# A change to a kernel

A Trainium2 kernel in raw Bass. Each change is traced through the code before it is run; then its result is given, and at the end why.

## The inputs

From the reference program:

~~~python
D_MODEL = 1024
BATCH = 1
SEQ = 1024
DEPTH = 1
MIX_WIDTH = D_MODEL
PLE_DIM = 256
DA_WIDTH = MIX_WIDTH // 2
DA_HEADS = 4
DA_V_DIM = DA_WIDTH // DA_HEADS
DA_HEAD_DIM = DA_V_DIM // 2
ROT_DIM = DA_HEAD_DIM // 4
ROPE_THETA = 500000.0
Q_BLOCK = 128
HG_WIDTH = MIX_WIDTH - DA_WIDTH
HG_HEADS = 4
HG_KEY_DIM = HG_WIDTH // HG_HEADS
HG_VAL_DIM = HG_WIDTH // HG_HEADS
CHUNK = 64
D_FF = 2816
CONV_WIDTH = 3
EPS = 1e-6
IN_SPLIT_SIZES = (
    DA_HEADS * 2 * DA_HEAD_DIM,
    DA_HEADS * 2 * DA_HEAD_DIM,
    DA_HEADS * DA_V_DIM,
    HG_HEADS * HG_KEY_DIM,
    HG_HEADS * HG_KEY_DIM,
    HG_HEADS * HG_KEY_DIM,
    HG_HEADS * HG_VAL_DIM,
    HG_HEADS * HG_VAL_DIM,
)
IN_COLS = sum(IN_SPLIT_SIZES)
IN_SPLIT_POINTS = tuple(int(c) for c in np.cumsum(IN_SPLIT_SIZES)[:-1])
HEAD_DIM = 64
CONV_HEADS = 4
ATTN_HEADS = 8
SGU_HEADS = 4
CONV_W = CONV_HEADS * HEAD_DIM
ATTN_W = ATTN_HEADS * HEAD_DIM
SGU_W = SGU_HEADS * HEAD_DIM
D_MIX = CONV_W + ATTN_W + SGU_W
def setup_inputs(seed=0):
    out = dict(first_inputs(seed))
    for name, value in second_inputs(seed + 1).items():
        if name != "x":
            out[name + "_2"] = value
    return out
def setup_inputs(seed=0):
    import zlib
    import numpy as np
    out = dict(_drawn_inputs(seed))
    spreads = {}
    factors = {'lam_q1': 64.0,
     'hg_lb_gamma': 3.104,
     'ffn_conv_b': 5.149,
     'norm_ple_g': 6.537,
     'q_norm_g_2': 5.144,
     'k_norm_g_2': 7.132,
     'sgu_norm_g_2': 6.376,
     'sgu_b_2': 4.696,
     'norm3_g_2': 36.358}
    for name, (base, spread) in spreads.items():
        noise = np.random.default_rng([zlib.crc32(name.encode()), seed]).standard_normal(out[name].shape)
        drawn = base * np.exp(spread * noise) if base else spread * noise
        out[name] = jnp.asarray(drawn.astype(out[name].dtype))
    for name, factor in factors.items():
        out[name] = (out[name] * factor).astype(out[name].dtype)
    return out
~~~

## The kernel

This version passes the check below. Parts that the changes do not touch are left out, as marked.

~~~python
import itertools
from contextlib import ExitStack
import numpy as np
import concourse.bass as bass
from concourse import mybir
F32 = mybir.dt.float32
F32R = mybir.dt.float32r
I32 = mybir.dt.int32
ALU = mybir.AluOpType
ACT = mybir.ActivationFunctionType
AX_X = mybir.AxisListType.X
P = 128
T = 1024
HALF = 512
KT = 8
FT = 22
# ... lines 17 to 19 left out
HEADS = 4
# ... lines 21 to 72 left out
Q_MIX, Q_FFN, Q_PLE, Q_1, Q_2, Q_3 = range(0, 6 * KT, KT)
H_MIX, H_PLE, H_1, H_3 = range(0, 4 * KT, KT)
E_A22, E_S1, E_S3, E_A11, E_S2, E_A12, E_S4 = range(7)
B_OF = ("T4", "T1", "T3", "B11", "T2", "B21", "B22")
BANK = (0, 1, 2, 3, 4, 3, 4)
BANK_FIRST = (0, 4, 1, 6, 5, 6, 5)
COMB = {"T4": 0, "T1": 1, "T3": 2, "T2": 3}
KORD = (0, 4, 1, 5, 2, 6, 3, 7)
KFIN = (4, 5, 6, 7, 0, 1, 2, 3)
DORD = (E_A22, E_A11, E_S1, E_A12, E_S3, E_S2, E_S4)
SUMS = (E_S1, E_S3, E_S2, E_S4)
HIDDEN = ("T4", "T1", "T3", "T2", "B11", "B21", "B22")
KPAIR = KT // 2
SQ_POOL = (0, 6)
# ... lines 87 to 89 left out
T_ALL = 15
# ... lines 91 to 93 left out
        self.turn, self.n_pairs = turn, n_pairs
# ... lines 95 to 112 left out
        self.before = [max([m for m in range(n) if self.slot[m] == self.slot[n]], default=None)
                       for n in range(self.entries)]
# ... lines 115 to 182 left out
FF1 = Plan(0, FT, (2, 2, 2, 2, 3), None, ((0, (1, 3, 0, 2)), (4, (3, 2, 0, 1)), (19, (1, 2, 0, 3)), (26, (1, 2, 3, 0))))
# ... lines 184 to 235 left out
def bass_two_blocks(nc, io):
    ctx = ExitStack()
    with ctx:
        def at(name, cols, off, dt=F32, parts=P):
            shape = [parts, *cols] if isinstance(cols, tuple) else [parts, cols]
            return nc.alloc_sbuf_tensor_at(name, shape, dt, offset=SBUF_BASE + off)
        def sem(name):
            return ctx.enter_context(nc.semaphore(name))
        KB = 1024
# ... lines 245 to 254 left out
        TMP = 188 * KB
        pad_a = at("pad_a", (2, 1032), TMP)
        sq = at("sq", (2, 1032), TMP)
        c_buf = at("c_buf", T, TMP + 8256)
        ss = at("ss", T, TMP + 8256 + 4096)
# ... lines 260 to 354 left out
        class Operands:
# ... lines 356 to 370 left out
            def block(self, name, j, low):
                if name == "B11":
                    return self.first[j][low][:, :]
                if name in ("B21", "B22"):
                    c = HALF * (name == "B22")
                    return self.lower[j][low][:, c:c + HALF]
                return self.comb[j][low][:, COMB[name], :]
# ... lines 378 to 380 left out
        of1 = Operands("fa", ((0, 8, 32, 36, 40, 42), (120, 24, 64, 44, 84, 86), (48, 104, 16, 92, 20, 22),
                              (56, 96, 76, 68, 72, 74)), (112, 116), ((24, 48), (0, 8), (56, 16)), (-7, 32),
                       ((80, 82, 88, 90), (40, 42, 44, 46)), (84,))
        of2 = Operands("fb", ((0, 8, 16, 20, 24, 26), (28, 36, 44, 48, 52, 54), (56, 96, 72, 76, 64, 66),
                              (104, 120, 80, 84, 68, 70)), (88, 92), ((28, 36), (0, 8), (56, 44)), (-7, 16),
                       ((88, 90, 92, 94),), ())
        def last_sum(q):
# ... lines 388 to 393 stand in the diff
        pad = at("pad", 1032, TMP)
        def entry_square(n):
            return sq[:, 0, 0:T] if n == 2 else of1.square[(0, 1, 0, 0, 1, 0, 1, 0)[n]][:, :]
# ... lines 397 to 400 left out
        ps = ctx.enter_context(nc.psum_tensor("ps", [P, 8, HALF], F32))
        def banks(a, n=2):
            return ps[:, a:a + n, :].rearrange("p a b -> p (a b)")
        gate_row, conv, upper = banks(5), banks(5), ps[:, 7, :]
        x_back = nc.dram_tensor("x_back", (P, KT, T), F32, kind="Internal").ap()
        qk_factors = nc.dram_tensor("qk_factors", (HEADS - 1, 4, 4, T // 4), F32, kind="Internal").ap()
        hidden = [nc.dram_tensor(f"hidden{ff.turn}", (ff.n_mids, P, 7, HALF), F32, kind="Internal").ap()
                  for ff in (FF1, FF2)]
# ... lines 409 to 414 left out
        w_split = sem("w_split")
# ... lines 416 to 422 left out
        sq_ready = sem("sq_ready")
        ss_ready = sem("ss_ready")
# ... lines 425 to 510 left out
        t_stage = sem("t_stage")
        t_hi = sem("t_hi")
        t_lo = sem("t_lo")
# ... lines 514 to 545 left out
        e_out = sem("e_out")
        block = ctx.enter_context(nc.Block())
        @block.sync
        def _(sp_):
# ... lines 550 to 613 left out
            def weights(name, u0, n, cols=(T, T), first=0, skip=0):
                src = io[name]
# ... lines 616 to 658 left out
            def load_down(ff, of, name, m, i):
# ... lines 660 to 681 left out
                src = io[name][2 * m + i % 2, :, i // 2 * HALF:(i // 2 + 1) * HALF]
# ... lines 683 to 690 left out
            def load_block(ff, of, n):
# ... lines 692 to 700 left out
                src = hidden[ff.turn][ms[0]:ms[-1] + 1, :, HIDDEN.index(B_OF[DORD[at_]]), :]
                sp_.dma_start(of.wait_[n % 2][:, 0:len(ms), :], src.rearrange("m p t -> p m t")
                              ).then_inc(block_in[n % 2], 16)
            def load_emb(ff, name, v, h):
# ... lines 705 to 711 left out
                elif h:
                    sp_.wait_ge(e_lo, ff.entry(ff.n_pairs - 1, E_A22) + 1)
                    sp_.wait_ge(s_ready, ff.sum_no["pair", ff.n_pairs - 1, E_S1])
                else:
                    sp_.wait_ge(e_lo, ff.entry(ff.n_pairs - 1, E_S3) + 1)
                sp_.dma_start(quarter[2 + h], io[name][v, :, h * HALF:(h + 1) * HALF]
                              ).then_inc(quarter_in[2 + h], 16)
            def load_p(ff, name, k):
                sp_.wait_ge(f_full, ff.done(ff.n_pairs - 1, E_S1))
# ... lines 721 to 762 left out
            def spread_qk_factors(p):
# ... lines 764 to 767 left out
                for t in range(2):
                    for hh in range(2):
                        src = qk_factors[p - 1, :, 2 * t + hh, :].rearrange("(o r) c -> o r c", o=1)
                        sp_.dma_start(spread_qk[64 * hh:64 * hh + 64, t, :].rearrange("p (r c) -> p r c", r=4),
                                      src.to_broadcast([64, 4, T // 4])).then_inc(qk_fac_in, 16)
# ... lines 773 to 783 left out
        def _(pool):
# ... lines 785 to 826 left out
            def sums_of_squares(q, k):
                pool.wait_ge(sq_ready, q + k + 1)
                if k:
# ... lines 830 to 836 stand in the diff
                    pool.wait_ge(w_hi_done, u + 1)
                    nc.gpsimd.tensor_tensor(w_lo[:, s, 0:cols], w_raw[:, s, 0:cols],
                                            w_hi[:, s, 0:cols].bitcast(F32), ALU.subtract).then_inc(w_split, 1)
                    if ff.turn == 0 and u == u0 + 1:
                        low(ff, ff.entry(0, E_A22), quarter[3])
                    if u0 + 2 <= u < u0 + 2 + SQ_POOL[ff.turn]:
                        sums_of_squares(q, u - u0 - 2)
            def low(ff, e, src):
                r = ff.place(e)
                pool.wait_ge(e_hi_done, e + 1)
                nc.gpsimd.tensor_tensor(ring(w_lo, r), src, ring(w_hi, r).bitcast(F32),
                                        ALU.subtract).then_inc(e_lo, 1)
            def feed_forward(ff, of, u0):
# ... lines 850 to 860 left out
                for q in range(ff.n_pairs):
# ... lines 862 to 866 left out
                    elif ff.turn:
                        pool.wait_ge(e_lo, FF1.down_entry(FF1.groups[-1][0], E_S4) + 1)
# ... lines 869 to 872 left out
                    if q == 0 and ff.turn:
                        pool.wait_ge(t_stage, STAGES + 3)
# ... lines 875 to 880 left out
                    if q == 0:
                        pool.wait_ge(t_stage, STAGES * (ff.turn + 1))
# ... lines 883 to 893 left out
                def down_low(m, i):
                    jj = ff.depth_of[m]
                    src = {E_A22: of.raw[jj][3], E_S3: of.raw[jj][2], E_A11: of.raw[jj][0],
                           E_A12: of.raw[jj][1]}.get(i, of.sums[jj][:, :])
                    low(ff, ff.down_entry(m, i), src)
                def combine(m, i):
                    jj = ff.depth_of[m]
                    total, (q0, q1, q2, q3) = of.sums[jj][:, :], of.raw[jj]
                    if i == E_S1:
# ... lines 903 to 907 left out
                        elif jj == 0:
                            pool.wait_ge(e_lo, ff.entry(ff.n_pairs - 1, E_S4) + 1)
                        tt(total, q2, q3, ALU.add).then_inc(s_ready, 1)
                    elif i == E_S3:
                        loaded(("down", m), 0)
                        pool.wait_ge(s_ready, ff.sum_no["down", m, E_S1])
                        tt(q2, q0, q2, ALU.subtract).then_inc(s_ready, 1)
                    elif i == E_S2:
                        pool.wait_ge(e_lo, ff.down_entry(m, E_S1) + 1)
                        tt(total, total, q0, ALU.subtract).then_inc(s_ready, 1)
                    else:
                        loaded(("down", m), 1)
                        pool.wait_ge(e_lo, ff.down_entry(m, E_S2) + 1)
                        tt(total, total, q1, ALU.subtract).then_inc(s_ready, 1)
# ... lines 922 to 947 left out
        def _(pe):
# ... lines 949 to 966 left out
            def gemm_half(u, hf, s, hi, lo, nk, wait_k=None, first=0, end=None):
# ... lines 968 to 1030 left out
            def row_sums(*sources, first=0, more=False):
                for n, src in enumerate(sources):
                    ends = n + 1 == len(sources)
                    for half, ones in enumerate((lower_rows, upper_rows)):
                        for r in range(4):
                            c = 2 * r + half
                            last = mm(ps[32 * r:32 * r + 32, 7, first:first + P], ones, src[:, c * P:(c + 1) * P],
                                      start=half == 0 and n == 0, stop=half == 1 and ends and not more,
                                      skip_group_check=True)
                if more:
                    for r in range(4):
                        last = mm(ps[32 * r:32 * r + 32, 7, first:first + P], guard[:, 32 * r:32 * r + 32],
                                  ident[:, :], start=False, stop=True, skip_group_check=True)
                last.then_inc(st_sum, 1)
# ... lines 1045 to 1071 left out
            def product(ff, of, q, i):
# ... lines 1073 to 1078 left out
                elif q:
                    if q == 1 and i in (2, 3):
                        pe.wait_ge(rstd_ready, 5 if ff.turn else 2)
# ... lines 1082 to 1087 stand in the diff
                i = DORD[at_]
                n = 7 * g + at_
                ms = ff.groups[g]
                pe.wait_ge(block_lo, ff.block0 + n + 1)
                if n == 0:
                    pe.wait_ge(hid_ready, 22 + 2 * ff.n_pairs if ff.turn else ff.n_pairs)
                elif n == 1:
                    pe.wait_ge(e_out, 2 * KT * ff.turn + KT)
                    pe.wait_ge(f_read, 7 * (ff.pair0 + ff.n_pairs))
# ... lines 1097 to 1114 left out
            def embed(ff, v):
                n = ff.pair0 + ff.n_pairs - 1
                for h in range(2):
                    r = ff.place(ff.emb_entry(v, h))
                    pe.wait_ge(e_lo, ff.emb_entry(v, h) + 1)
                    for t in range(2):
                        for hf in range(2):
                            e = KT * v + 4 * h + 2 * t + hf
                            if e >= 4 and v == 0:
                                pe.wait_ge(e_out, 2 * KT * ff.turn + e - 3)
                            elif v == 0:
                                pe.wait_ge(f_read, 7 * n + (5 if e < 3 else 6))
                            elif e >= KT + 3:
                                pe.wait_ge(e_out, 2 * KT * ff.turn + e - 2)
# ... lines 1129 to 1144 left out
            def feed_forward(ff, of, u_last, n_stat, ss_count):
                t0 = T_ALL * ff.turn
                for first, end in ((0, 2), (2, 3)):
                    for i in range(4):
# ... lines 1149 to 1152 left out
                        for j in range(first, end):
                            pe.wait_ge(t_lo, t0 + T_USED[j])
                            product_step(ff, of, 0, i, j, BANK_FIRST[i], j == 0, False, False)
                for i in LAST:
                    pe.wait_ge(t_lo, t0 + T_LAST[i])
# ... lines 1158 to 1171 stand in the diff
                        product(ff, of, q, i)
                        if q == 1 and i == 0:
# ... lines 1174 to 1180 left out
            for k in range(KT + 2):
# ... lines 1182 to 1188 left out
                if k == KT:
                    pe.wait_ge(param_in, 32)
                    pe.wait_ge(ss_ready, KT)
# ... lines 1192 to 1356 left out
            row_sums(hkd_flat)
# ... lines 1358 to 1367 left out
            for u in range(U_OUTH + 1, U_OUTH + KT):
                for hf in range(2):
                    for k in range(HEADS):
# ... lines 1371 to 1387 stand in the diff
                    gemm_loop(u0, KT, a_hi, a_lo, KT, first=1)
                    return
# ... lines 1390 to 1396 left out
            embedding(N_PLE, Q_PLE, H_PLE, U_PLE, 0)
# ... lines 1398 to 1401 left out
            def second_unit(hf, first, end):
# ... lines 1403 to 1411 left out
            pe.wait_ge(ss_ready, Q_1 + KT)
# ... lines 1413 to 1560 left out
        def _(dve):
            tt = nc.vector.tensor_tensor
            ts = nc.vector.tensor_scalar
            stt = nc.vector.scalar_tensor_tensor
            steps = [0]
            def step(ins):
                ins.then_inc(dve_step, 1)
                steps[0] += 1
                dve.wait_ge(dve_step, steps[0])
# ... lines 1570 to 1651 left out
            def first_sum(k):
                dve.wait_ge(sq_ready, k + 1)
                if k:
                    dve.wait_ge(ss_ready, k)
                tt(ss[:, :], ss[:, :], sq[:, k % 2, 0:T], ALU.add).then_inc(ss_ready, 1)
# ... lines 1657 to 1677 left out
            def row_max(h, qt, m):
# ... lines 1679 to 1683 left out
                ts(rows[:, m, 1:2], rows[:, m, 0:1], -0.125, None, ALU.mult).then_inc(max_ready, 1)
# ... lines 1685 to 1710 left out
            def low(h, t, m):
                dve.wait_ge(qk_high, 4 * h + 2 * (1 - t) + m + 1)
                r, o = slice(64 * m, 64 * m + 64), slice(64 * (1 - m), 64 * (1 - m) + 64)
                hi = (dkk if t else dqs)[h % 2][m][r, :].bitcast(F32)
                ins = tt(dkl[h % 2][r, :] if t else dqs[h % 2][m][o, :], dq[h % 2][r, t, :], hi, ALU.subtract)
                if m:
                    ins.then_inc(qk_low, 1)
# ... lines 1718 to 1728 left out
            for h in range(HEADS):
# ... lines 1730 to 1735 left out
                for qt in range(KT):
# ... lines 1737 to 1748 left out
                    if h + 1 < HEADS:
# ... lines 1750 to 1754 left out
                        elif qt == 4:
                            for part in range(3):
                                rotate(h + 1, 0, part)
                        elif qt == 5:
# ... lines 1759 to 1770 stand in the diff
            def hg_norm(h, bank=None):
                if bank is None:
# ... lines 1773 to 1775 left out
                step(stt(mix[:, HEADS + h, :], mix[:, HEADS + h, :], col("hgn"),
                         spread_g[:, :] if bank is None else banks(bank), ALU.mult, ALU.mult))
# ... lines 1778 to 1792 left out
            for h in range(HEADS):
# ... lines 1794 to 1804 left out
                def decay_pairs(l):
                    src, first = decays(l)
# ... lines 1807 to 1852 left out
                def decay(l, g):
                    hs, n = 1 << l, HALF >> (l + 1)
                    src, first = decays(l)
# ... lines 1856 to 1924 left out
            def add_to_x(u, k, old=None, bank=0):
                for hf in range(2):
                    c = slice(hf * HALF, (hf + 1) * HALF)
# ... lines 1928 to 1946 stand in the diff
                step(stt(t1, a[:, 0:HALF], gk, t3, ALU.mult, ALU.subtract))
                step(stt(t2, b[:, HALF:T], g4, t1, ALU.mult, ALU.add))
                step(stt(t3, b[:, HALF:T], g4, t3, ALU.mult, ALU.subtract))
                stt(t4, b[:, 0:HALF], g4, t2, ALU.mult, ALU.subtract).then_inc(t_stage, 1)
            def lows(of, which, jj, gain):
                k = jj
                t0 = T_ALL * which + 3 * jj
# ... lines 1954 to 1960 stand in the diff
                dve.wait_ge(t_hi, t0 + 1)
                stt(of.first[jj][1][:, :], x[:, k, 0:HALF], col(gain, k), of.first[jj][0][:, :].bitcast(F32),
                    ALU.mult, ALU.subtract).then_inc(t_lo, 1)
                if jj == KPAIR - 1:
                    for name, high in (("T3", 5), ("T4", 6), ("T2", 6)):
                        one(name, high)
# ... lines 1967 to 1972 stand in the diff
            def lower_low(of, which, jj, gain):
                k4 = jj + KPAIR
# ... lines 1975 to 2001 stand in the diff
                    step(stt(x[:, k, :], x[:, k, :], col("final", k), rstd[:, :], ALU.mult, ALU.mult))
                nc.vector.memset(ss[:, :], 0.0).then_inc(ss_zero, 1)
                dve.wait_ge(xf_ready, 2)
                scaled(KORD[0])
                for n in range(KT):
                    add_to_x(u0 + n, KORD[n], bank=2 if n in (1, KT - 1) else 0)
                    if n < 5:
                        scaled(KORD[n + 1])
                    elif n == 5:
                        scaled(KORD[6])
                        scaled(KORD[7])
                    dve.wait_ge(acc_free, half_no(u0 + n, 1))
                    if n in (2, 4):
                        lows(of, 1, n // 2 - 1, gain)
                    elif n in (1, 3):
                        staged(of, n // 2, gain)
                    elif n == 5:
                        dve.wait_ge(b_free, 1)
                        staged(of, 2, gain)
                        lows(of, 1, 2, gain)
                staged(of, 3, gain)
# ... lines 2023 to 2029 stand in the diff
                    n = ff.added(g, at_, c)
                    row, hf = {E_S1: (c + KPAIR, 1), E_A12: (c, 0), E_S4: (c, 1)}.get(i, (c + KPAIR, 0))
# ... lines 2032 to 2040 left out
            def block_low(ff, of, n):
                g = n // 7
                if g < len(ff.groups):
                    d = len(ff.groups[g])
                    hi, lo = of.ring[n % 3]
                    dve.wait_ge(block_hi, ff.block0 + n + 1)
                    tt(lo[:, 0:d, :], of.wait_[n % 2][:, 0:d, :], hi[:, 0:d, :].bitcast(F32),
                       ALU.subtract).then_inc(block_lo, 1)
            x11, x12 = x[:, 0:KPAIR, 0:HALF], x[:, 0:KPAIR, HALF:T]
            x21, x22 = x[:, KPAIR:KT, 0:HALF], x[:, KPAIR:KT, HALF:T]
# ... lines 2051 to 2053 left out
            def downs(ff, of, h, gain):
                def low(k):
                    dve.wait_ge(h_hi, h + KFIN.index(k) + 1)
# ... lines 2057 to 2063 stand in the diff
                            for j in range(2):
                                r = slice(2 * j, 2 * j + 2)
                                dve.wait_ge(x_add, ff.added(g, 5, 2 * j + 1))
# ... lines 2067 to 2072 left out
                        block_low(ff, of, 7 * g + at_ + 3)
                low(4)
                low(5)
                dve.wait_ge(x_add, ff.add_end)
                add_up(1)
                low(6)
# ... lines 2079 to 2083 left out
                for n in range(KPAIR + 1, KT):
                    add_up(n)
            def hidden_sums(m):
                b11, b12, b21, b22 = (hbuf[:, n // 2, n % 2 * HALF:(n % 2 + 1) * HALF] for n in range(4))
                t4, t1, t3, t2 = (hcomb[:, n, :] for n in range(4))
                if m:
                    dve.wait_ge(hid_out, 48 * m)
                step(tt(t1, b11, b12, ALU.subtract))
                step(tt(t2, b22, t1, ALU.add))
                step(tt(t3, b22, b12, ALU.subtract))
                tt(t4, b21, t2, ALU.subtract).then_inc(hid_comb, 1)
            def lower_row(ff, q, between, first, second):
                n = 7 * (ff.pair0 + q)
                bk = BANK if q else BANK_FIRST
                dve.wait_ge(p1_out, ff.pair0 + q + 1)
# ... lines 2099 to 2105 stand in the diff
                tt(first, ps[:, bk[E_A22], :], between, ALU.add).then_inc(f_read, 1)
                tt(second, between, ps[:, bk[E_S1], :], ALU.subtract).then_inc(f_read, 1)
                tt(uv[:, 1, :], uv[:, 0, :], ps[:, bk[E_S1], :], ALU.subtract).then_inc(f_read, 1)
                dve.wait_ge(f_read, n + 5)
            for n in range(KT):
                k = KORD[n]
                dve.wait_ge(acc_free, half_no(U_OUT + n, 1))
# ... lines 2113 to 2125 stand in the diff
            def gated_tile(q):
                n = 7 * q
                bk = BANK if q else BANK_FIRST
                gate = pad[:, 1:T + 1]
                left, right = pad[:, 1:HALF + 1], pad[:, HALF + 1:T + 1]
                if q == 0:
                    lower_row(FF1, q, right, left, right)
# ... lines 2133 to 2135 left out
                else:
                    lower_row(FF1, q, right, gate_row[:, 0:HALF], gate_row[:, HALF:T])
                    if q + 1 == FF1.n_pairs:
                        block_low(FF1, of1, 0)
                    tt(gate, gate_row, rstd[:, :], ALU.mult).then_inc(gated, 1)
                dve.wait_ge(f_full, FF1.done(q, E_A12))
                tt(uv[:, 0, :], ps[:, bk[E_A12], :], rstd[:, 0:HALF], ALU.mult).then_inc(f_read, 1)
                dve.wait_ge(f_full, FF1.done(q, E_S4))
# ... lines 2144 to 2151 left out
                step(stt(conv, gate, col("conv_w1", q), conv, ALU.mult, ALU.add))
                stt(conv, pad[:, 2:T + 2], col("conv_w2", q), conv, ALU.mult, ALU.add).then_inc(conv_done, 1)
                if q in (2, 4, 6, 8):
                    differences(slice(q // 2 - 1, q // 2))
                dve.wait_ge(act_done, q + 1)
# ... lines 2157 to 2168 stand in the diff
            def final_low(k):
                dve.wait_ge(h_hi, H_1 + k + 1)
                stt(a_lo[:, k, :], x[:, k, :], dcol("fin_n1", k), a_hi[:, k, :].bitcast(F32), ALU.mult,
                    ALU.subtract).then_inc(h_lo, 1)
            def add_squares(k):
                dve.wait_ge(sq_ready, Q_1 + k + 1)
                tt(fss[:, :, :], fss[:, :, :], (fsq, fsq2)[k == KT - 2][:, :, :], ALU.add).then_inc(ss_ready, 1)
                dve.wait_ge(ss_ready, Q_1 + k + 1)
            def embedding(u0, turn, rs):
# ... lines 2178 to 2180 left out
                dve.wait_ge(ss_ready, Q_PLE + KT if turn == 0 else Q_3 + KT)
                dve.wait_ge(e_out, 2 * KT * (turn + 1))
# ... lines 2183 to 2209 left out
            ts(fin, ps[:, 7, 0:P], 1.0 / T, EPS, ALU.mult, ALU.add).then_inc(st_var, 1)
# ... lines 2211 to 2215 left out
            ts(both, both, EPS, None, ALU.add).then_inc(st_var, 1)
# ... lines 2217 to 2252 left out
            for t, gain in enumerate((dcol("qn"), col("kn"))):
                stt(sk[0][:, t, :], sk[0][:, t, :], gain, banks(4 - 2 * t), ALU.mult, ALU.mult).then_inc(qk2_ready, 1)
# ... lines 2255 to 2363 left out
        def _(act):
            def av(out, in_, f, **kw):
                return nc.scalar.activation(out, in_, f, **kw)
            steps = [0]
            def step(ins):
                ins.then_inc(act_step, 1)
                steps[0] += 1
                act.wait_ge(act_step, steps[0])
# ... lines 2372 to 2495 left out
            def mix_high(k, hi):
                act.wait_ge(mix_ready, max(k + 1, HEADS))
                av(hi[:, :], mix[:, k, :], ACT.Copy).then_inc(f_hi, 1)
            def weights_high(u):
                act.wait_ge(w_in[u % 2], 16 * (u // 2 + 1))
                act.wait_ge(acc_full, half_no(u - 2, 1))
                av(w_hi[:, u % 2, :], w_raw[:, u % 2, :], ACT.Copy).then_inc(w_hi_done, 1)
            for h in range(HEADS):
# ... lines 2504 to 2514 left out
                av(hvt[:, :, :], banks(2).rearrange("p (c e) -> p c e", c=KT), ACT.Copy).then_inc(v_ready, 1)
                if h + 1 < HEADS:
                    weights_high(u + 5)
                for l in range(LEVELS):
                    for g in range(2):
# ... lines 2520 to 2524 left out
                        av(hkd_flat[:, g * HALF:(g + 1) * HALF].rearrange("p (n h t) -> p n h t", h=2, t=hs),
                           halves(hk, l, g * HALF, HALF), ACT.Copy).then_inc(k_joined, 1)
# ... lines 2527 to 2531 left out
                for d in range(2):
# ... lines 2533 to 2535 left out
                    av(hkd[:, :, :], banks(2).rearrange("p (c e) -> p c e", c=KT),
                       ACT.Copy).then_inc(kdt_ready, 1)
# ... lines 2538 to 2547 left out
                av(mix[:, HEADS + h, :], banks(6), ACT.Copy).then_inc(ho_out, 1)
# ... lines 2549 to 2551 left out
            def rounded(first, last, m):
                act.wait_ge(mix_ready, m)
                for k in range(first, last):
                    av(b_hi[:, k, :], mix[:, k, :], ACT.Copy).then_inc(f_hi, 1)
# ... lines 2556 to 2559 left out
            def square_of(q, n, u):
                act.wait_ge(acc_free, half_no(u, 1))
                if n >= 2:
                    act.wait_ge(ss_ready, q + n - 1)
                av(sq[:, n % 2, 0:T], x[:, KORD[n], :], ACT.Square).then_inc(sq_ready, 1)
            def late_square(turn, n):
                q = (Q_FFN, Q_2)[turn]
                if turn:
                    out = late_sq[turn][n % 2][:, :]
                    if n >= SQ_POOL[turn] + 2:
                        act.wait_ge(ss_ready, q + n - 1)
                else:
                    out = entry_square(n)
                    if n > 2:
                        act.wait_ge(ss_ready, q + (2, 2, 4, 5, 8)[n - 3])
                av(out, x[:, KORD[n], :], ACT.Square).then_inc(sq_ready, 1)
            def highs(of, jj, gain):
                av(of.first[jj][0][:, :], x[:, jj, 0:HALF], ACT.Copy, scale=col(gain, jj)).then_inc(t_hi, 1)
                av(of.lower[jj][0][:, :], x[:, jj + KPAIR, :], ACT.Copy, scale=col(gain, jj + KPAIR)).then_inc(t_hi, 1)
            def output_weights_high(u, cols):
# ... lines 2580 to 2582 left out
                av(w_hi[:, u % 2, 0:cols], w_raw[:, u % 2, 0:cols], ACT.Copy).then_inc(w_hi_done, 1)
            def combined_high(of, which, jj):
                act.wait_ge(t_stage, STAGES * which + jj + 1)
                if jj < KPAIR - 1:
                    av(of.comb[jj][0][:, :, :], of.stage[jj][:, :, :], ACT.Copy).then_inc(t_hi, 1)
                    return
# ... lines 2589 to 2595 stand in the diff
            def leave_embedding(turn, e):
                k, hf = e // 2, e % 2
                act.wait_ge(e_mm, 2 * KT * turn + e + 1)
                av(emb[k][:, hf * HALF:(hf + 1) * HALF], ps[:, (FF1, FF2)[turn].emb_bank(e), :], ACT.Copy).then_inc(e_out, 1)
            def entry_high(ff, of, e):
# ... lines 2601 to 2605 left out
                if before is not None:
# ... lines 2607 to 2611 left out
                if what == "emb":
                    act.wait_ge(quarter_in[2 + i], 16 * ff.load_no[kind])
                    src = quarter[2 + i]
                else:
                    jj = ff.depth_of[q] if what == "down" else 0
                    part = {E_A11: 0, E_A12: 1, E_A22: 3}.get(i)
                    if part is not None:
                        act.wait_ge(quarter_in[part] if jj == 0 else raw_in[jj - 1][part],
                                    16 * ff.load_no[what, q, part])
                        src = of.raw[jj][part]
                    else:
                        act.wait_ge(s_ready, ff.sum_no[kind])
                        src = of.raw[jj][2] if i == E_S3 else of.sums[jj][:, :]
                        if what == "pair" and i == E_S4:
                            src = last_sum(q)
                av(ring(w_hi, ff.place(e)), src, ACT.Copy).then_inc(e_hi_done, 1)
            def copy_first(ff, q):
                act.wait_ge(f_full, ff.done(q, E_A11))
                if q == 0:
                    act.wait_ge(ss_ready, (Q_2 if ff.turn else Q_FFN) + SQ_POOL[ff.turn])
# ... lines 2632 to 2638 left out
                av(first_copy(q), ps[:, bk[E_A11], :], ACT.Copy).then_inc(p1_out, 1)
# ... lines 2640 to 2645 left out
            def tile_square(q, k):
                act.wait_ge(hid_ready, FF1.n_pairs + 2 * q + k + 1)
# ... lines 2648 to 2650 left out
            def squares(q):
                tile_square(q, 0)
                tile_square(q, 1)
            def block_high(ff, of, n):
# ... lines 2655 to 2658 left out
                if n == 0:
                    act.wait_ge(f_full, ff.done(ff.n_pairs - 1, E_S3))
                elif n < 3:
                    act.wait_ge(f_full, ff.done(ff.n_pairs - 1, E_S4))
# ... lines 2663 to 2666 left out
                av(of.ring[n % 3][0][:, 0:d, :], of.wait_[n % 2][:, 0:d, :], ACT.Copy).then_inc(block_hi, 1)
            def feed_forward(ff, of, n_stat, first_part, second_part):
                last = ff.n_pairs - 1
                for q in range(ff.n_pairs):
                    for i in range(7):
# ... lines 2672 to 2678 left out
                            copy_first(ff, q)
                        if q == last and i in (E_S2, E_A12):
                            round_embedding(ff.turn, i - E_S2)
# ... lines 2682 to 2688 stand in the diff
                        if q == 0 and ff.turn == 0 and i == E_S1:
                            late_square(ff.turn, 1)
                        if q == 0 and i == E_S4:
# ... lines 2692 to 2716 left out
            def ends(ff, q, gain, u0):
                def high(k):
# ... lines 2719 to 2722 left out
                    av(a_hi[:, k, :], x[:, k, :], ACT.Copy, scale=col(gain, k)).then_inc(h_hi, 1)
                def square(n):
                    if n > 1:
                        act.wait_ge(ss_ready, q + n - 1)
                    av(sq[:, n % 2, 0:T], x[:, KFIN[n], :], ACT.Square).then_inc(sq_ready, 1)
# ... lines 2728 to 2734 left out
                av(w_hi[:, 0, :], w_raw[:, 0, :], ACT.Copy).then_inc(w_hi_done, 1)
# ... lines 2736 to 2753 left out
                av(w_hi[:, 1, :], w_raw[:, 1, :], ACT.Copy).then_inc(w_hi_done, 1)
# ... lines 2755 to 2778 left out
            def final_high(k):
                if k < KT - 1:
                    act.wait_ge(a_free, k + 1)
                av(a_hi[:, k, :], x[:, k, :], ACT.Copy, scale=dcol("fin_n1", k)).then_inc(h_hi, 1)
            def embedding(u0, turn, n):
                row_sqrt(n)
                keep_rstd(n)
                for k in range(KT):
# ... lines 2787 to 2798 left out
                    else:
                        if k == KT - 1:
                            final_high(KT - 1)
                            act.wait_ge(ss_ready, Q_1 + KT - 2)
                        to = fsq2 if k == KT - 2 else fsq
                        av(to[:, 0, :], x[:, k, :], ACT.Square)
                        av(to[:, 1, :], x[:, k, :], ACT.Square, scale=col("final", k)).then_inc(sq_ready, 1)
# ... lines 2806 to 2842 left out
            def square(p, t):
# ... lines 2844 to 2956 left out
def kernel(**inputs):
# ... lines 2958 to 3017 left out
    io = {k: nc.dram_tensor(f"in_{k}", a.shape, mybir.dt.from_np(a.dtype), kind="ExternalInput").ap()
          for k, a in arrays.items()}
    io["out"] = nc.dram_tensor("out_x", (P, KT, T), F32, kind="ExternalOutput").ap()
# ... lines 3021 to 3024 left out
~~~

## The check

Each version is built for the chip and then run in the instruction-level simulator with its race detector on. The run must end, and the outputs must be finite and agree with the reference within bounds. A version can fail by a data race, a semaphore race, a deadlock, NaN or inf, wrong values, a read of memory that it has not written, or a refusal by the build. The simulator fills memory that was never written with NaN and refuses most reads of bytes that still belong to an earlier tile.

## Change 1, to the kernel above

~~~diff
--- before.py
+++ after.py
@@ -388,6 +388,11 @@
             return asum[:, :] if q else chunk[:, :]
         def first_copy(q):
             return chunk[:, :] if q == 1 else uv[:, 0, :]
+        early = at("early", (2, HALF), -15 * KB)
+        def last_first(of):
+            if of is of1:
+                return early[:, 0, :], early[:, 1, :]
+            return of.stage[KPAIR - 1][:, COMB["T4"], :], of.stage[KPAIR - 1][:, COMB["T1"], :]
         hbuf = at("hbuf", (2, T), -15 * KB)
         hcomb = at("hcomb", (4, HALF), 112 * KB)
         late_sq = [of1.square, of2.square]
@@ -830,7 +835,7 @@
                     pool.wait_ge(ss_ready, q + k)
                 else:
                     pool.wait_ge(ss_zero, 1)
-                nc.gpsimd.tensor_tensor(ss[:, :], ss[:, :], sq[:, k % 2, 0:T], ALU.add).then_inc(ss_ready, 1)
+                nc.gpsimd.tensor_tensor(ss[:, :], ss[:, :], sq[:, k % 2, 0:T], ALU.add).then_inc(ss_ready, 1 if k < 5 else 3)
             def lows_and_sums(ff, u0, cols, q):
                 for u in range(u0, u0 + KT):
                     s = u % 2
@@ -1082,6 +1087,8 @@
                     pe.wait_ge(f_read, 7 * (n - 1) + (3, 5, 5, 6, 7)[i])
                 bank = (BANK if q else BANK_FIRST)[i]
                 for j in range(KPAIR):
+                    if q == 0 and i == 5 and j > 1:
+                        pe.wait_ge(t_lo, T_ALL * ff.turn + T_ALL - KPAIR + 1 + j)
                     product_step(ff, of, q, i, j, bank, j == 0 and i != 5, j == KPAIR - 1 and i != 3,
                                  j == KPAIR - 1)
             def downward(ff, of, g, at_):
@@ -1158,14 +1165,13 @@
                     product_step(ff, of, 0, i, KPAIR - 1, BANK_FIRST[i], False, i != E_A11, True)
                 pe.wait_ge(t_lo, t0 + T_LAST[E_A22] + 1)
                 product(ff, of, 0, 4)
-                pe.wait_ge(t_lo, t0 + T_ALL)
                 product(ff, of, 0, 5)
                 product(ff, of, 0, 6)
                 pe.wait_ge(ss_ready, ss_count)
+                pe.wait_ge(sq_ready, ss_count)
                 if ff.turn:
-                    row_sums(ss)
+                    row_sums(ss, of2.square[0], of2.square[1])
                 else:
-                    pe.wait_ge(sq_ready, ss_count)
                     row_sums(ss, entry_square(KT - 2), entry_square(KT - 1))
                 for q in range(1, ff.n_pairs):
                     for i in range(7):
@@ -1371,17 +1377,23 @@
                         gated_half(u, hf, k)
             feed_forward(FF1, of1, U_OUTH + KT - 1, N_FFN, Q_FFN + KT)
             def embedding(n, q0, h0, u0, turn):
-                pe.wait_ge(e_out, 2 * KT * turn + KT + 6)
+                if not turn:
+                    pe.wait_ge(e_out, KT + 6)
                 for at_, k in enumerate(KFIN):
                     pe.wait_ge(h_lo, h0 + at_ + 1)
                     for hf in range(2):
                         k_step(u0, hf, k, 0, a_hi, a_lo, KT, at_=at_)
                 pe.wait_ge(e_out, 2 * KT * (turn + 1))
-                pe.wait_ge(ss_ready, q0 + KT)
-                row_sums(ss)
                 for hf in range(2):
                     for k in range(KT):
-                        if hf == 0 and k == 6:
+                        if hf == 0 and k == (0 if turn else 3):
+                            pe.wait_ge(ss_ready, q0 + KT)
+                            if turn:
+                                pe.wait_ge(sq_ready, q0 + KT)
+                                row_sums(ss, sq[:, 0, 0:T], sq[:, 1, 0:T])
+                            else:
+                                row_sums(ss)
+                        if (hf, k) == ((0, 6) if turn else (1, 1)):
                             row_bcast(n, 5)
                         k_step(u0 + 1, hf, k, 1, a_hi, a_lo, KT, 2 + hf)
                 if turn:
@@ -1759,12 +1771,12 @@
                             low(h + 1, 1, 0)
                         elif qt == 6:
                             low(h + 1, 1, 1)
-                        elif qt == 7:
-                            low(h + 1, 0, 0)
-                            low(h + 1, 0, 1)
                 combine(h, KT - 1)
                 da_guard(h)
                 evict(sum(slots[3 * KT - 3:3 * KT], []), u_next, next_)
+                if h + 1 < HEADS:
+                    low(h + 1, 0, 0)
+                    low(h + 1, 0, 1)
                 evict(sum(slots[3 * KT:], []), u_next, next_)
             def chunks(buf, size):
                 return buf.rearrange("p (n t) -> p n t", t=size)
@@ -1928,19 +1940,23 @@
                     dve.wait_ge(acc_full, half_no(u, hf))
                     tt(x[:, k, c], ps[:, bank + hf, :], x[:, k, c] if old is None else old[:, c],
                        ALU.add).then_inc(acc_free, 1)
-            def staged(of, jj, gain):
+            def staged(of, jj, gain, part=0):
                 k, k4 = jj, jj + KPAIR
                 gk, g4 = col(gain, k), col(gain, k4)
                 a, b = x[:, k, :], x[:, k4, :]
                 t1, t2, t3, t4 = (of.stage[jj][:, COMB[t], :] for t in ("T1", "T2", "T3", "T4"))
                 if jj == KPAIR - 1:
+                    scaled, t1 = last_first(of)
                     t0 = STAGES * (of is of2) + jj
-                    step(ts(t3, a[:, HALF:T], gk, None, ALU.mult))
-                    stt(t1, a[:, 0:HALF], gk, t3, ALU.mult, ALU.subtract).then_inc(t_stage, 1)
+                    if part < 2:
+                        step(ts(scaled, a[:, HALF:T], gk, None, ALU.mult))
+                        stt(t1, a[:, 0:HALF], gk, scaled, ALU.mult, ALU.subtract).then_inc(t_stage, 1)
+                    if part == 1:
+                        return
                     dve.wait_ge(t_stage, t0 + 1)
                     stt(t2, b[:, HALF:T], g4, t1, ALU.mult, ALU.add).then_inc(t_stage, 1)
-                    stt(t3, b[:, HALF:T], g4, t3, ALU.mult, ALU.subtract).then_inc(t_stage, 1)
-                    dve.wait_ge(t_stage, t0 + 2)
+                    stt(t3, b[:, HALF:T], g4, scaled, ALU.mult, ALU.subtract).then_inc(t_stage, 1)
+                    dve.wait_ge(t_stage, t0 + 3)
                     stt(t4, b[:, 0:HALF], g4, t2, ALU.mult, ALU.subtract).then_inc(t_stage, 1)
                     return
                 step(ts(t3, a[:, HALF:T], gk, None, ALU.mult))
@@ -1954,7 +1970,8 @@
                 def one(name, high):
                     c = COMB[name]
                     dve.wait_ge(t_hi, t0 + high)
-                    tt(of.comb[jj][1][:, c, :], of.stage[jj][:, c, :], of.comb[jj][0][:, c, :].bitcast(F32),
+                    src = last_first(of)[1] if name == "T1" else of.stage[jj][:, c, :]
+                    tt(of.comb[jj][1][:, c, :], src, of.comb[jj][0][:, c, :].bitcast(F32),
                        ALU.subtract).then_inc(t_lo, 1)
                 if jj == KPAIR - 1:
                     one("T1", 4)
@@ -1967,6 +1984,8 @@
                     return
                 if jj < 2:
                     lower_low(of, which, jj, gain)
+                elif which == 0:
+                    staged(of, KPAIR - 1, gain, 1)
                 dve.wait_ge(t_hi, t0 + 3)
                 tt(of.comb[jj][1][:, :, :], of.stage[jj][:, :, :], of.comb[jj][0][:, :, :].bitcast(F32),
                    ALU.subtract).then_inc(t_lo, 1)
@@ -1975,27 +1994,23 @@
                 dve.wait_ge(t_hi, T_ALL * which + 3 * jj + 2)
                 stt(of.lower[jj][1][:, :], x[:, k4, :], col(gain, k4), of.lower[jj][0][:, :].bitcast(F32),
                     ALU.mult, ALU.subtract).then_inc(t_lo, 1)
-            def late_sums(turn, q, first, end):
+            def late_sums(q, first, end):
                 for n in range(first, end):
-                    if turn:
-                        dve.wait_ge(sq_ready, q + n + 1)
+                    dve.wait_ge(sq_ready, q + n + 1)
+                    if n == 1:
+                        tt(banks(2), entry_square(0), entry_square(1), ALU.add).then_inc(ss_ready, 2)
+                    else:
                         dve.wait_ge(ss_ready, q + n)
-                        tt(ss[:, :], ss[:, :], late_sq[turn][n % 2][:, :], ALU.add).then_inc(ss_ready, 1)
-                    else:
-                        dve.wait_ge(sq_ready, q + n + 1)
-                        if n == 1:
-                            tt(banks(2), entry_square(0), entry_square(1), ALU.add).then_inc(ss_ready, 2)
-                        else:
-                            dve.wait_ge(ss_ready, q + n)
-                            tt(ss[:, :] if n == 5 else banks(2), banks(2), entry_square(n),
-                               ALU.add).then_inc(ss_ready, 3 if n == 5 else 1)
-            def add_square(q, n, total, squares):
+                        tt(ss[:, :] if n == 5 else banks(2), banks(2), entry_square(n),
+                           ALU.add).then_inc(ss_ready, 3 if n == 5 else 1)
+            def add_square(q, n, total, squares, last):
                 dve.wait_ge(sq_ready, q + n + 1)
                 if n == 1:
                     tt(total, squares[0], squares[1], ALU.add).then_inc(ss_ready, 2)
                 else:
                     dve.wait_ge(ss_ready, q + n)
-                    tt(ss[:, :] if n == KT - 1 else total, total, squares[n % 2], ALU.add).then_inc(ss_ready, 1)
+                    tt(ss[:, :] if n == last else total, total, squares[n % 2],
+                       ALU.add).then_inc(ss_ready, KT - n if n == last else 1)
             def out_projection(u0, turn, of, gain):
                 def scaled(k):
                     dve.wait_ge(x_in[k], 16 * turn)
@@ -2023,7 +2038,6 @@
                 lows(of, 1, 3, gain)
                 for jj in (2, 3):
                     lower_low(of, 1, jj, gain)
-                late_sums(1, Q_2, SQ_POOL[1], KT)
             def add_down(ff, g, at_):
                 i = DORD[at_]
                 for c in range(4):
@@ -2057,7 +2071,9 @@
                     stt(a_lo[:, k, :], x[:, k, :], col(gain, k), a_hi[:, k, :].bitcast(F32), ALU.mult,
                         ALU.subtract).then_inc(h_lo, 1)
                 def add_up(n):
-                    add_square((Q_PLE, Q_3)[ff.turn], n, banks((5, 2)[ff.turn]), [sq[:, r, 0:T] for r in range(2)])
+                    if ff.turn == 0 or n < KT - 2:
+                        add_square((Q_PLE, Q_3)[ff.turn], n, banks((5, 2)[ff.turn]), [sq[:, r, 0:T] for r in range(2)],
+                                   KT - 3 if ff.turn else KT - 1)
                 for g in range(len(ff.groups)):
                     for at_ in range(7):
                         if g + 1 == len(ff.groups) and at_ == 6:
@@ -2099,7 +2115,7 @@
                 dve.wait_ge(f_full, ff.done(q, E_S2))
                 tt(uv[:, 0, :], ps[:, bk[E_S2], :], first_copy(q), ALU.add).then_inc(f_read, 1)
                 if ff.turn == 0 and q == 0:
-                    late_sums(0, Q_FFN, 3, KT - 2)
+                    late_sums(Q_FFN, 3, KT - 2)
                 dve.wait_ge(f_read, n + 1)
                 tt(between, ps[:, bk[E_S3], :], uv[:, 0, :], ALU.add).then_inc(f_read, 1)
                 dve.wait_ge(f_read, n + 2)
@@ -2113,13 +2129,13 @@
                 add_to_x(U_OUTH + n, k, xpart[n], 2 * (n % 2))
                 dve.wait_ge(acc_free, half_no(U_OUTH + n, 1))
                 if n % 2:
-                    staged(of1, n // 2, "norm_ffn")
+                    staged(of1, n // 2, "norm_ffn", 2 if n == KT - 1 else 0)
                 elif n:
                     lows(of1, 0, n // 2 - 1, "norm_ffn")
             lows(of1, 0, KPAIR - 1, "norm_ffn")
             for jj in (2, 3):
                 lower_low(of1, 0, jj, "norm_ffn")
-            late_sums(0, Q_FFN, 1, 3)
+            late_sums(Q_FFN, 1, 3)
             dve.wait_ge(ss_ready, Q_FFN + 3)
             for at_ in (0, T + 1):
                 step(nc.vector.memset(pad[:, at_:at_ + 1], 0.0))
@@ -2157,12 +2173,13 @@
                 if q > 1:
                     dve.wait_ge(hid_out, 48 * (q // 2))
                 tt(hbuf[:, q % 2, :], conv, uv_row, ALU.mult).then_inc(hid_ready, 1)
+                if q + 1 == FF1.n_pairs:
+                    block_low(FF1, of1, 1)
                 dve.wait_ge(hid_ready, q + 1)
                 if q % 2:
                     hidden_sums(q // 2)
             for q in range(FF1.n_pairs):
                 gated_tile(q)
-            block_low(FF1, of1, 1)
             block_low(FF1, of1, 2)
             downs(FF1, of1, H_PLE, "norm_ple")
             row_inverse(N_PLE, 1.0 / T)
@@ -2589,7 +2606,8 @@
                 for n, name in enumerate(("T1", "T2", "T3", "T4")):
                     c = COMB[name]
                     act.wait_ge(t_stage, STAGES * which + jj + n + 1)
-                    av(of.comb[jj][0][:, c, :], of.stage[jj][:, c, :], ACT.Copy).then_inc(t_hi, 1)
+                    src = last_first(of)[1] if name == "T1" else of.stage[jj][:, c, :]
+                    av(of.comb[jj][0][:, c, :], src, ACT.Copy).then_inc(t_hi, 1)
             def round_embedding(turn, k):
                 act.wait_ge(p_in[k], 16 * (turn + 1))
                 av(e_hi[:, k, :], p_raw[k][:, :], ACT.Copy).then_inc(p_hi, 1)
@@ -2682,7 +2700,7 @@
                         if q == last and i == E_A12:
                             block_high(ff, of, 0)
                         if q == 0 and ff.turn == 0:
-                            for n in ((), (), (2, 3), (4, 5), (6, 7), (), ())[i]:
+                            for n in ((), (), (2,), (3, 4, 5), (6, 7), (), ())[i]:
                                 late_square(ff.turn, n)
                         if q < last or i < E_A12:
                             entry_high(ff, of, ff.entry(q, i) + 4)
~~~

### Trace

1. Hunks in order.
   - `early` (2×512 fp32, 4 KiB) at -15 KB, and `last_first`.
   - Pool's `ss_ready` step is 3 at k=5.
   - `product` gains `t_lo` waits for q=0, i=5, j>1. The single `T_ALL` wait goes.
   - FF2's `row_sums` takes `ss` plus `of2.square[0]` and `[1]`. `sq_ready` is awaited in both turns.
   - PE `embedding`: the first `e_out` wait is kept only for turn 0. `row_sums` and `row_bcast` move, and turn 1 adds `sq` rows.
   - DVE `low(h+1,0,*)` moves behind `combine`, `da_guard` and one `evict`.
   - `staged` gets parts, and T1 and `scaled` get new homes.
   - `late_sums` loses turn 1. `add_square` gets `last`, and turn 1 stops at n=5.
   - `block_low(FF1, of1, 1)` moves into the last tile.
   - ACT reads T1 from `last_first`. Late squares are regrouped as (2,), (3,4,5), (6,7).

2. Staging, jj=3, turn 0. `KORD=(0,4,1,5,2,6,3,7)`. At n=6 the row added is 3, then `dve.wait_ge(acc_free, half_no(U_OUTH + n, 1))` runs, then `lows(of1,0,2)`, whose `elif which == 0` calls part 1. Part 1 reads only `a = x[:,3,:]`, which is complete. Row 7 is read in part 2 at n=7, after that row's own `acc_free` wait. Part 2 skips the `part < 2` block, so `scaled` and T1 are not recomputed and `t_stage` is not raised twice.

3. `t_stage` counts. jj=0..2 give 3, T1 gives t0+1=4, T2 gives 5, T3 gives 6, T4 gives 7. Does the early T1 confuse `combined_high`? For jj=2 it waits 3, and for T1 it waits 4; both are monotone. T3 now reads `scaled` and writes its own slot. In turn 1 `scaled` is the T4 slot, which T4 overwrites. `dve.wait_ge(t_stage, t0 + 3)` makes T3's read finish first. The algebra is unchanged: T1=a11-a12, T2=b22+T1, T3=b22-a12, T4=b21-T2.

4. T1 readers. ACT copies `last_first(of)[1]` after t0+1. DVE's `one("T1", 4)` uses the same source after `t_hi`. No printed reader still uses `stage[3][T1]` for of1. `hbuf` overlays `early` and is first written by tile 0's `tt(hbuf[:, q % 2, :], ...)`. DVE reaches that after `one("T1", 4)` waited for ACT's read. DVE's own read of `early` carries a `t_lo` increment, which PE awaits before the products that give `f_full`, which tile 0 awaits. The write is ordered. Which earlier tensor occupies -15..-11 KB at n=6 stands in lines left out.

5. Finer `t_lo` waits. The increments are jj=0: 3, jj=1: 3, jj=2: 2, jj=3: 5 (T1, first, T3, T4, T2), making 13. Then `lower_low` 2 and 3 give 14 and 15. Product i=5 uses B21 from `lower[j]`. At j=2 the wait is 15-4+1+2=14; at j=3 it is 15. Both match. Lower 0 and 1 come in the first six. Product 6 follows 15. Product 4 needs T2, count 13, and has its own wait.

6. FF2 sum. Pool gives +1 for k=0..4 and +3 for k=5, so Q_2+8. Pool's wait at k=5 is q+5, which holds. `copy_first` waits Q_2+6, now reached only at 8, after the same k=5 add. Squares 6 and 7 go to `late_sq[1][0]` and `[1]`, exactly the tiles PE now reads. `pe.wait_ge(sq_ready, ss_count)` covers their writes. Did the removed DVE waits protect a later writer? `of2.raw` lists offsets 88, 90, 92, 94, and the squares appear to be 88 and 92, so a down-load may overwrite them. Those loads serve the down phase, but their guard is in lines 660-681, left out. No printed line lets them go before PE's q=0 sums.

7. Turn 1 `add_square`. n=1 gives 2, n=2..4 give 5, and n=5 gives KT-5=3, total 8, and writes `ss`. ACT's square(6) waits q+5, when n=4 has been read from slot 0. square(7) waits q+6, met after n=5 has been read from slot 1. PE waits both semaphores and then reads `ss`, sq[0] and sq[1], so all eight squares are counted once. Later ACT writes in `embedding` come after `row_sqrt`, which needs this sum. In turn 0 `last` is 7, step 1, total 8 as before.

8. PE `embedding` order. In turn 0 `row_bcast` at (1,1) follows `row_sums` at (0,3); unit u0+1 uses banks 2 and 3, and the sum's partial sits in banks 5 and 6, free once `ss_ready` is full. In turn 1 `row_sums` at (0,0) is where it effectively was. The turn 1 `e_out` ≥ 30 wait is gone, so can u0 in banks 0 and 1 meet an unread embedding output? When PE issued e=15 it had waited 2·KT·turn+13, so outputs 13, 14 and 15 may be live. Turn 1's partial sum is in banks 2 and 3, so its live outputs cannot be there, while turn 0's partial occupies 5 and 6. A different `emb_bank` per plan fits the split condition, but its body is left out. The `e_out` wait for all 16 still precedes bank 7 and banks 5 and 6.

9. Late squares, turn 0. ACT at i=2 gives n=2, and DVE's `late_sums(Q_FFN, 1, 3)` needs sq count 3: met. At i=3, squares 3 and 4 wait q+2, and 5 waits q+4, which needs DVE's sum of n=3 in `lower_row`. Is that a cycle? DVE there needs `p1_out` and `f_full` of S2. Square 5 already sat at i=3 with that same wait, so its position relative to `copy_first` is unchanged, and square 3 still precedes it. The chain 4, 5, 8 then satisfies squares 6 (q+5) and 7 (q+8). Closed.

10. `block_low(1)` in tile 21 now precedes `hidden_sums(10)`. It waits for ACT's `block_high(1)`, which needs `f_full` of the last S4 and block data of group 0, mids 0 and 1, stored long before. DVE has itself read the last S4 product in this tile. A cycle would need the load of block 1 queued behind the store of mid 10; that order in the sync program is left out. The ring tiles at 0 and 8 KB are free after the last S4.

11. Moved `low(h+1,0,*)`. Both m halves keep their order and follow `low(h+1,1,*)`, so `qk_low` counts the same events. They now follow `combine(h, 7)`. If PE issued scores of head h+1 before head h's last scores, this would hang; the PE loop is left out. The call still precedes the tail `evict`, and no printed line shows PE going ahead.

12. Weighing. Every count formed here closes. The riskiest printed access is PE's read of `sq` and `of2.square`, closed by `pe.wait_ge(sq_ready, ...)`. Open items rest on unseen lines: the guard of the down-loads, the owner of -15 KB, FF2's `emb_bank`, the load order of block 1, and PE's order between heads. With no fault in the printed lines, the forecast is a pass, with a hang or a data race as the remaining risks.

Verdict before the run: it passes the check (chance of passing: 77 in 100).

### Result

The version passed the check. It also gave the right result on a Trainium2 chip.

## Why change 1 passed

A near version failed with a data race:

~~~text
PsumBankConflict: PSUM bank conflict (core 0): PE WRITE(ps) and the earlier DVE WRITE(ps) both use PSUM bank 2, partitions 0-31, and nothing orders them: the earlier instruction is DVE instruction #2287 and engine PE is only synchronized with DVE instructions through #2286.
Prior Instruction I-23952 : DVE TensorTensor wait:S[ss_ready]>=45 out=[dt.float32@ps_set+1024:[[4096, 128], [1, 1024]]] in=[dt.float32@ps_set+1024:[[4096, 128], [1, 1024]], dt.float32@sq_60_set+1032:[[2064, 128], [1, 1024]]] op=AluOpType.add  update:S[ss_ready]++1
[cut]
~~~

From that version to this one:

~~~diff
--- before.py
+++ after.py
@@ -1387,8 +1387,12 @@
                 for hf in range(2):
                     for k in range(KT):
-                        if hf == 0 and k == 3:
+                        if hf == 0 and k == (0 if turn else 3):
                             pe.wait_ge(ss_ready, q0 + KT)
-                            row_sums(ss)
-                        if hf == 1 and k == 1:
+                            if turn:
+                                pe.wait_ge(sq_ready, q0 + KT)
+                                row_sums(ss, sq[:, 0, 0:T], sq[:, 1, 0:T])
+                            else:
+                                row_sums(ss)
+                        if (hf, k) == ((0, 6) if turn else (1, 1)):
                             row_bcast(n, 5)
                         k_step(u0 + 1, hf, k, 1, a_hi, a_lo, KT, 2 + hf)
@@ -2000,5 +2004,5 @@
                         tt(ss[:, :] if n == 5 else banks(2), banks(2), entry_square(n),
                            ALU.add).then_inc(ss_ready, 3 if n == 5 else 1)
-            def add_square(q, n, total, squares):
+            def add_square(q, n, total, squares, last):
                 dve.wait_ge(sq_ready, q + n + 1)
                 if n == 1:
@@ -2006,5 +2010,6 @@
                 else:
                     dve.wait_ge(ss_ready, q + n)
-                    tt(ss[:, :] if n == KT - 1 else total, total, squares[n % 2], ALU.add).then_inc(ss_ready, 1)
+                    tt(ss[:, :] if n == last else total, total, squares[n % 2],
+                       ALU.add).then_inc(ss_ready, KT - n if n == last else 1)
             def out_projection(u0, turn, of, gain):
                 def scaled(k):
@@ -2067,5 +2072,7 @@
                         ALU.subtract).then_inc(h_lo, 1)
                 def add_up(n):
-                    add_square((Q_PLE, Q_3)[ff.turn], n, banks((5, 2)[ff.turn]), [sq[:, r, 0:T] for r in range(2)])
+                    if ff.turn == 0 or n < KT - 2:
+                        add_square((Q_PLE, Q_3)[ff.turn], n, banks((5, 2)[ff.turn]), [sq[:, r, 0:T] for r in range(2)],
+                                   KT - 3 if ff.turn else KT - 1)
                 for g in range(len(ff.groups)):
                     for at_ in range(7):
~~~

The fragile place is turn 1 of PE's `embedding`. `k_step(u0 + 1, hf, k, 1, a_hi, a_lo, KT, 2 + hf)` writes banks 2 and 3, the pair `banks((5, 2)[ff.turn])` that holds turn 1's running sum of squares.

The near version called `row_sums` at `hf == 0 and k == 3` in both turns, so its `pe.wait_ge(ss_ready, q0 + KT)` came after the steps k=0, 1 and 2 into bank 2. The message's DVE add waits for `ss_ready` 45. With `Q_3` = 40 that is n=5: it reads slot 1 of `sq` and writes ps+1024, bank 2. PE was ordered only through the DVE instruction before it. Turn 0 escapes, because its sum is in banks 5 and 6.

Here turn 1 takes `k == (0 if turn else 3)`, so PE waits for 48 before its first write to bank 2. The n=5 add still reads `banks(2)`, but writes `ss` and raises the count from 45 to 48; no later add touches the bank. `pe.wait_ge(sq_ready, q0 + KT)` covers the last two squares.

The deciding rule is in the message and the Trainium skill's PSUM page: two engines on one bank and quadrant must be ordered. The skill says such a collision raises an error on silicon. The near version was not run on a chip.

The trace in hindsight. The forecast was right. Step 8 decided it only in part: it put turn 1's sum in banks 2 and 3, unit u0+1 in the same banks, and `row_sums` at (0,0). It never joined them to say that the `ss_ready` wait there keeps PE off bank 2, and step 12 ranked the reads of `sq` and `of2.square` as riskiest instead. Step 7's counts (2, then 5, then 8) are the ones that make the wait for 48 sufficient. The passing run settles, for the simulator, the doubts that rested on left-out lines: the guard of the loads in step 6, the owner of -15 KB in step 4, `emb_bank` in step 8, the load order in step 10 and the PE loop in step 11.

To carry over. When a wait moves inside a matmul loop, check which PSUM banks the iterations ahead of it write, separately for each turn, against the banks in which another engine still accumulates.
